# A change to a kernel

A Trainium2 kernel in Tile. Each change is traced through the code before it is run; then its result is given, and at the end why.

## The inputs

From the reference program:

~~~python
D_MODEL = 2048
BATCH = 1
SEQ = 512
DEPTH = 1
CTX_LEN = 256
GRID_W = 64
N_DIR = 2
MIX_WIDTH = D_MODEL
GLA_HEADS = 4
GLA_WIDTH = MIX_WIDTH // 2
GLA_DV = GLA_WIDTH // GLA_HEADS
GLA_DK = GLA_DV // 2
GLA_LR = 16
GLA_NORMALIZER = 16.0
MLSTM_HEADS = 4
MLSTM_WIDTH = MIX_WIDTH - GLA_WIDTH
MLSTM_DV = MLSTM_WIDTH // MLSTM_HEADS
MLSTM_DK = MLSTM_DV // 2
CHUNK = 64
D_FF = 128 * ((8 * D_MODEL // 3 + 127) // 128)
CONV_K = 3
EPS = 1e-6
PROJ_SIZES = (GLA_HEADS * GLA_DK, GLA_HEADS * GLA_DK, GLA_WIDTH, GLA_WIDTH, GLA_LR,
              MLSTM_HEADS * MLSTM_DK, MLSTM_HEADS * MLSTM_DK, MLSTM_WIDTH, MLSTM_WIDTH,
              N_DIR * 2 * MLSTM_HEADS)
PROJ_WIDTH = sum(PROJ_SIZES)
PROJ_SPLITS = tuple(int(s) for s in np.cumsum(PROJ_SIZES)[:-1])
kernel_name = 'hymba_gla_mlstm_convffn_prefix_block'
_drawn_inputs = setup_inputs
def setup_inputs(seed: int = 0) -> dict:
    key = jax.random.key(seed)
    ks = jax.random.split(key, 20)
    f32 = jnp.float32
    L = DEPTH
    def nrm(k, shape, s):
        return jax.random.normal(k, shape, f32) * s
    gate_base = jnp.array([0.0, 3.0], f32)[None, None, :, None]
    return {
        'x': nrm(ks[0], (BATCH, SEQ, D_MODEL), 1.0),
        'c': nrm(ks[1], (BATCH, D_MODEL), 1.0),
        'ctx': nrm(ks[2], (BATCH, CTX_LEN, D_MODEL), 1.0),
        'c_ctx': nrm(ks[3], (D_MODEL,), 1.0),
        'w_mod': nrm(ks[4], (L, D_MODEL, 6 * D_MODEL), D_MODEL ** -0.5),
        'b_mod': nrm(ks[5], (L, 6 * D_MODEL), 0.01),
        'g_norm1': 1.0 + nrm(ks[6], (L, D_MODEL), 0.05),
        'g_norm2': 1.0 + nrm(ks[7], (L, D_MODEL), 0.05),
        'w_in': nrm(ks[8], (L, D_MODEL, PROJ_WIDTH), D_MODEL ** -0.5),
        'gla_w_lr': nrm(ks[9], (L, N_DIR, GLA_LR, GLA_HEADS * GLA_DK), GLA_LR ** -0.5),
        'gla_b_lr': nrm(ks[10], (L, N_DIR, GLA_HEADS * GLA_DK), 0.1),
        'mlstm_b_gate': gate_base + nrm(ks[11], (L, N_DIR, 2, MLSTM_HEADS), 0.1),
        'gla_g_norm': 1.0 + nrm(ks[12], (L, GLA_DV), 0.05),
        'mlstm_g_norm': 1.0 + nrm(ks[13], (L, MLSTM_DV), 0.05),
        'w_out': nrm(ks[14], (L, MIX_WIDTH, D_MODEL), MIX_WIDTH ** -0.5),
        'w_up': nrm(ks[15], (L, D_MODEL, 2 * D_FF), D_MODEL ** -0.5),
        'conv_w': nrm(ks[16], (L, CONV_K, CONV_K, D_FF), 1.0 / CONV_K),
        'conv_b': nrm(ks[17], (L, D_FF), 0.01),
        'w_down': nrm(ks[18], (L, D_FF, D_MODEL), D_FF ** -0.5),
        'g_final': 1.0 + nrm(ks[19], (D_MODEL,), 0.05),
    }
def setup_inputs(seed=0):
    import zlib
    import numpy as np
    out = dict(_drawn_inputs(seed))
    spreads = {}
    factors = {'b_mod': 2.802,
     'gla_b_lr': 2.848,
     'gla_g_norm': 3.113,
     'mlstm_g_norm': 4.485,
     'conv_b': 21.515}
    for name, (base, spread) in spreads.items():
        noise = np.random.default_rng([zlib.crc32(name.encode()), seed]).standard_normal(out[name].shape)
        drawn = base * np.exp(spread * noise) if base else spread * noise
        out[name] = __import__('jax').numpy.asarray(drawn.astype(out[name].dtype))
    for name, factor in factors.items():
        out[name] = (out[name] * factor).astype(out[name].dtype)
    return out
~~~

## The kernel

This version passes the check below. Parts that the changes do not touch are left out, as marked.

~~~python
from contextlib import ExitStack, nullcontext
import numpy as np
import concourse.bacc as bacc
import concourse.bass as bass
import concourse.tile as tile
from concourse import mybir
from concourse._compat import with_exitstack
from concourse.bass_utils import run_bass_kernel_spmd
F32 = mybir.dt.float32
F32R = mybir.dt.float32r
U8 = mybir.dt.uint8
AF = mybir.ActivationFunctionType
ALU = mybir.AluOpType
PSUM = bass.MemoryType.PSUM
P = 128
D = 2048
KT = D // P
KP = KT // 2
T = 512
TJ = T // P
TC = 256
CJ = TC // P
H = 4
DK = 128
DV = 256
ROWS, GW = 8, 64
FF = 5504
NF = FF // P
EPS = 1e-6
SCALE = DK ** -0.5
DECAY = 1.0 / 16.0
LEVELS = [1, 2, 4, 8, 16, 32, 64]
QUADS = [4] * 10 + [3]
GROUPS = [[0, 1], [2, 3], [4, 5], [6, 7], [8, 9, 10]]
GLA_COLS = {"q": 0, "k": 512, "v": 1024, "g": 2048, "lr": 3072}
ML_COLS = {"q": 3088, "k": 3600, "v": 4112, "g": 5136, "lr": 6160}
C_ID, C_LS, C_US, C_SEG = (P * i for i in range(4))
C_SA = C_SEG + T
C_ONE = C_SA + 32
C_END = C_ONE + 1
def constants():
    c = np.zeros((P, C_END), np.float32)
    i = np.arange(P)
    c[:, C_ID : C_ID + P] = np.eye(P)
    c[:, C_LS : C_LS + P] = i[:, None] > i[None, :]
    c[:, C_US : C_US + P] = i[:, None] < i[None, :]
    c[:, C_SEG : C_SEG + T] = np.arange(T) % P > 0
    c[:, C_SA : C_SA + 32] = i[:, None] % 32 == np.arange(32)[None, :]
    c[:, C_ONE] = 1.0
    return c
def masks():
    m = np.zeros((P, len(LEVELS), P), np.float32)
    a, z = np.arange(P)[:, None], np.arange(P)[None, :]
    for n, b in enumerate(LEVELS):
        m[:, n, :] = (a // (2 * b) == z // (2 * b)) & (a // b != z // b)
    return m
@with_exitstack
def block_kernel(ctx: ExitStack, tc: tile.TileContext, a: dict, out: bass.AP):
    nc = tc.nc
    V, S, G, PE = nc.vector, nc.scalar, nc.gpsimd, nc.tensor
    def pool(stack, name, bufs=1, space=None):
        if space is None:
            return stack.enter_context(tc.tile_pool(name=name, bufs=bufs))
        return stack.enter_context(tc.tile_pool(name=name, bufs=bufs, space=space))
    def sub(o, x, y):
        V.tensor_tensor(out=o, in0=x, in1=y, op=ALU.subtract)
    def mul(o, x, y):
        V.tensor_tensor(out=o, in0=x, in1=y, op=ALU.mult)
    def add(o, x, y):
        V.tensor_tensor(out=o, in0=x, in1=y, op=ALU.add)
    def split(hi, lo, x):
        S.copy(hi, x)
        sub(lo, x, hi.bitcast(F32))
    pinned = [False]
    def mm(*args, **kw):
        ins = PE.matmul(*args, **kw)
        if pinned[0]:
            tc.keep_in_program_order(ins)
    def mm3(o, ah, al, bh, bl, start, stop, **kw):
        mm(o, ah, bh, start=start, stop=False, **kw)
        mm(o, ah, bl, start=False, stop=False, **kw)
        mm(o, al, bh, start=False, stop=stop, **kw)
    keep = pool(ctx, "keep")
    cst = keep.tile([P, C_END], F32, name="cst")
    cols = keep.tile([P, 148], F32, name="cols")
    msk = keep.tile([P, len(LEVELS), P], U8, name="msk")
    csil = keep.tile([P, KT], F32, name="csil")
    modc = {n: keep.tile([P, KT], F32, name=f"mod{n}") for n in (2, 3, 4, 5)}
    wraw = pool(ctx, "wraw", 4)
    whi = pool(ctx, "whi", 2)
    wlo = pool(ctx, "wlo", 2)
    actp = pool(ctx, "actp")
    yp = pool(ctx, "yp")
    psA = pool(ctx, "psA", 6, PSUM)
    psB = pool(ctx, "psB", 2, PSUM)
    def cc(off, n=P, p=P):
        return cst[0:p, off : off + n]
    ident = cc(C_ID)
    ones = cst[:, C_ONE : C_ONE + 1].to_broadcast([P, P])
    gn1, gn2, gnf, gnh = cols[:, 0:16], cols[:, 16:32], cols[:, 128:144], cols[:, 144:148]
    bmod = cols[:, 32:128]
    def acc(name, shape=(P, T)):
        return psA.tile(list(shape), F32, name=name, tag="acc")
    def psb(name, shape=(P, T)):
        return psB.tile(list(shape), F32, name=name, tag="psb")
    def ytile(k, name, shape=(P, T)):
        return yp.tile(list(shape), F32, name=name, tag=f"y{k}")
    def acttile(k, part, name):
        return actp.tile([P, T], F32R, name=name, tag=f"a{part}{k}")
    def rsqrt(v, t, o):
        S.activation(t, v, AF.Ln)
        S.activation(o, t, AF.Exp, scale=-0.5)
        mul(t, o, o)
        mul(t, t, v)
        V.tensor_scalar(out=t, in0=t, scalar1=-0.5, scalar2=1.5, op0=ALU.mult, op1=ALU.add)
        mul(o, o, t)
    def mean_eps(v, ps, n):
        V.tensor_scalar(out=v, in0=ps, scalar1=1.0 / n, scalar2=EPS, op0=ALU.mult, op1=ALU.add)
    fillers = []
    loads, rate = [0], [3]
    def load_split(src, name, n=2, w=512):
        raw = wraw.tile([P, n, w], F32, name=f"raw_{name}", tag="raw")
        hi = whi.tile([P, n, w], F32R, name=f"hi_{name}", tag="hi")
        lo = wlo.tile([P, n, w], F32R, name=f"lo_{name}", tag="lo")
        nc.sync.dma_start(raw, src)
        with tc.high_priority():
            split(hi, lo, raw)
        loads[0] += 1
        for _ in range(rate[0] + (loads[0] % 4 == 0)):
            if fillers:
                fillers.pop(0)()
        return hi, lo
    def unit(src, name, xh, xl, n=4):
        accs = [acc(f"{name}_{i}") for i in range(n)]
        for kp in range(KP):
            wh, wl = load_split(src[kp], f"{name}_{kp}", w=P * n)
            for i in range(n):
                for kk in range(2):
                    k = 2 * kp + kk
                    mm3(accs[i], wh[:, kk, P * i : P * i + P], wl[:, kk, P * i : P * i + P],
                        xh[k], xl[k], k == 0, k == KT - 1)
        return accs
    def mod_load(region, n):
        raws = []
        for q in range(4):
            raws.append((wraw if q == 3 else mraw).tile([P, 4, 256], F32, name=f"raw_m{region}_{n}_{q}", tag="raw"))
            nc.sync.dma_start(raws[q], a["w_mod1"][8 * region + n, q])
        return raws
    def mod_rows(region, n, raws):
        bank = psb(f"ps_m{region}_{n}")
        ps = bank[:, 0:256]
        for q in range(4):
            for g in range(4):
                mm(ps[32 * g : 32 * g + 32, :], cact[:, 4 * q + g, :], raws[q][:, g, :],
                   start=(q == 0), stop=(q == 3), skip_group_check=True)
        rows = tmp.tile([P, 256], F32, name=f"rows_m{region}_{n}", tag="rows")
        with tc.high_priority():
            S.copy(rows, ps)
        return bank, rows
    def mod_cols(region, n, bank, rows):
        pc = bank[:, 256:260].rearrange("p (b c) -> p b c", c=2)
        for b in range(2):
            mm(pc[:, b, :], rows[:, P * b : P * b + P], cc(C_SA, 2), start=True, stop=True)
        with tc.high_priority():
            for b in range(2):
                k = 2 * n + b
                if region == 1:
                    V.tensor_scalar(out=scol[:, k, :], in0=pc[:, b, :], scalar1=bp1[:, k : k + 1],
                                    scalar2=gn1[:, k : k + 1], op0=ALU.add, op1=ALU.mult)
                else:
                    V.tensor_scalar(out=shcol[:, k, :], in0=pc[:, b, :], scalar1=bmod[:, k : k + 1],
                                    scalar2=None, op0=ALU.add)
    def mod_chunk(region, n, k, parts):
        name = f"m{region}_{n}_{k}"
        raw = mod_tile("raw", k, name)
        nc.sync.dma_start(raw, a["w_mod2"][region - 2, n, k])
        if k == 0:
            parts += [mod_tile("sum", i, name) for i in range(2)]
        dv, po = parts
        c = csil[:, k : k + 1]
        with tc.high_priority():
            if k == 0:
                V.tensor_scalar(out=dv, in0=raw, scalar1=c, scalar2=None, op0=ALU.mult)
            elif k == 1:
                S.activation(po, raw, AF.Copy, scale=c)
            elif k % 2 == 0:
                V.scalar_tensor_tensor(out=dv, in0=raw, scalar=c, in1=dv, op0=ALU.mult, op1=ALU.add)
            else:
                S.activation(raw, raw, AF.Copy, scale=c)
                G.tensor_tensor(out=po, in0=po, in1=raw, op=ALU.add)
        if k == KT - 1:
            G.tensor_tensor(out=po, in0=po, in1=dv, op=ALU.add)
    def mod_end(region, n, parts):
        po = parts[1]
        ps = psb(f"mc{region}_{n}", (P, 4))
        for i in range(4):
            tc.keep_in_program_order(PE.matmul(ps[:, i : i + 1], po[:, P * i : P * i + P], cst[:, C_ONE : C_ONE + 1],
                                               start=True, stop=True))
        o = modc[region][:, 4 * n : 4 * n + 4]
        add(o, ps, bmod[:, 16 * region + 4 * n : 16 * region + 4 * n + 4])
        if region == 4:
            V.scalar_tensor_tensor(out=o, in0=o, scalar=1.0, in1=gn2[:, 4 * n : 4 * n + 4], op0=ALU.add, op1=ALU.mult)
    def mod_fillers(regions, lag):
        steps = []
        for region in regions:
            for n in range(4):
                parts = []
                for k in range(KT):
                    steps.append(lambda r=region, n=n, k=k, p=parts: mod_chunk(r, n, k, p))
                steps.append(lambda r=region, n=n, p=parts: mod_end(r, n, p))
        if lag == 0:
            for i in range(len(steps) - 1, 0, -1):
                if i % (KT + 1) == KT:
                    steps[i:i] = [lambda: None] * 10
        else:
            for i in range(KT, len(steps) - 1, KT + 1):
                end = steps.pop(i)
                steps.insert(i + lag, end)
        return steps
    def project_chunk(kp, wh, wl, o, g, first=0, last=KT - 1):
        ks = list(enumerate((2 * kp, 2 * kp + 1)))
        if g < 2:
            c = slice(P * g, P * g + P)
            for kk, k in ks:
                mm3(o, wh[:, kk, c], wl[:, kk, c], hx[0][k], hx[1][k], k == first, k == last)
        elif g < 4:
            for b in range(2):
                js = slice(P * (2 * g - 4 + b), P * (2 * g - 3 + b))
                for kk, k in ks:
                    mm3(o[:, b, :], hx[0][k][:, js], hx[1][k][:, js], wh[:, kk, 256:], wl[:, kk, 256:],
                        k == first and b == 0, k == last, skip_group_check=True)
        else:
            js = slice(P * (g - 4), P * (g - 3))
            for kk, k in ks:
                mm3(o, hc[0][k][:, js], hc[1][k][:, js], wh[:, kk, P:], wl[:, kk, P:], k == first, k == last)
    BANKS = [(P, T)] * 2 + [(P, 2, DV)] * 2 + [(P, DK + DV)] * 2
    def project(h):
        banks = [acc(f"a{h}_{g}", BANKS[g]) for g in range(6)]
        for kp in range(KP):
            wh, wl = load_split(a["w_heads"][h, kp], f"h{h}_{kp}")
            for g in range(6):
                project_chunk(kp, wh, wl, banks[g], g)
        return banks
    def early_group(kp, g, w, sums):
        ps = psb(f"a1_{kp}_{g}", BANKS[g])
        project_chunk(kp, *w, ps, g, 2 * kp, 2 * kp + 1)
        o = old = sums[g]
        if g < 4 and kp in (0, EARLY):
            pl, tag = (actp, f"ah{KT - 4 + g}") if kp == 0 else (yp, f"y{4 + g}")
            o = sums[g] = pl.tile(list(BANKS[g]), F32, name=f"e{kp}_{g}", tag=tag)
        scale = SCALE if g == 0 else 1.0
        with tc.high_priority():
            if kp == 0:
                S.activation(o, ps, AF.Copy, scale=scale)
            else:
                return V.scalar_tensor_tensor(out=o, in0=ps, scalar=scale, in1=old, op0=ALU.mult, op1=ALU.add).ins
    def project_first():
        banks = [acc(f"a0_{g}", BANKS[g]) for g in range(6)]
        sums = [None] * 4 + [early[:, j, :] for j in range(CJ)]
        for r in (1, 0):
            mod_cols(r, 0, *mod_rows(r, 0, mod_load(r, 0)))
        with tc.high_priority():
            modulate(0)
        w1 = load_split(a["w_heads"][1, 0], "h1_0")
        raws = {1: mod_load(1, 1), 0: mod_load(0, 1)}
        for kp in range(KP):
            for g in range(6):
                if kp == 0 and g == 2:
                    rows = mod_rows(1, 1, raws[1])
                if g == 5 and kp + 1 < KP:
                    rows = mod_rows(0, kp + 1, raws[0])
                ins = early_group(kp, g, w1, sums)
                if g == 2:
                    with tc.issue_after(ins) if kp else nullcontext():
                        w0 = load_split(a["w_heads"][0, kp], f"h0_{kp}")
                    if kp + 2 < KP:
                        raws[1] = mod_load(1, kp + 2)
                    if kp == 0:
                        mod_cols(1, 1, *rows)
            if kp + 1 < KP:
                mod_cols(0, kp + 1, *rows)
                modulate(kp + 1)
            for g in range(6):
                if g == 3 and kp + 2 < KP:
                    rows = mod_rows(1, kp + 2, raws[1])
                project_chunk(kp, *w0, banks[g], g)
                if g == 2 and kp + 1 < KP:
                    w1 = load_split(a["w_heads"][1, kp + 1], f"h1_{kp + 1}")
                    if kp + 2 < KP:
                        raws[0] = mod_load(0, kp + 2)
                if g == 3 and kp + 2 < KP:
                    mod_cols(1, kp + 2, *rows)
        return banks, sums
    st_h = ExitStack()
    states = pool(st_h, "states")
    glr = states.tile([48, T + TC], F32, name="glr")
    acol = states.tile([P, 2, CJ + TJ, H], F32, name="acol")
    thr = states.tile([P, 2, TJ, H], F32, name="thr")
    gccol = states.tile([P, 2, H], F32, name="gccol")
    wc = states.tile([P, 2, CJ, H], F32, name="wc")
    negg = states.tile([36, T], F32, name="negg")
    bg = states.tile([36, 2], F32, name="bg")
    st_hc = ExitStack()
    hcp = pool(st_hc, "hcp")
    hx = ([], [])
    hc = ([], [])
    EARLY = 4
    early = hcp.tile([P, CJ, DK + DV], F32, name="early")
    st_0 = ExitStack()
    xp = pool(st_0, "xp")
    tmp = pool(st_0, "tmp0", 2)
    mraw = pool(st_0, "mraw", 4)
    wsm = xp.tile([P, KT, 32], F32, name="wsm")
    cact = xp.tile([P, KT, 32], F32, name="cact")
    cv = xp.tile([P, 32], F32, name="cv")
    ce = xp.tile([P, 32], F32, name="ce")
    bp1 = xp.tile([P, KT], F32, name="bp1")
    scol = xp.tile([P, KT, 2], F32, name="scol")
    shcol = xp.tile([P, KT, 2], F32, name="shcol")
    ssum = xp.tile([P, T + TC], F32, name="ssum")
    nc.sync.dma_start(cv, a["cvec"])
    xl, xc = [], []
    for k in range(KT):
        xl.append(ytile(k, f"xl{k}"))
        xc.append(actp.tile([P, TC], F32, name=f"xc{k}", tag=f"al{k}"))
        nc.sync.dma_start(xl[k], a["xT"][k])
        nc.sync.dma_start(xc[k], a["ctxT"][k])
    nc.sync.dma_start(cst, a["consts"])
    nc.sync.dma_start(cols, a["cols"])
    S.preload_act_table_set("natural_log_exp_and_others")
    S.activation(ce, cv, AF.Exp, scale=-1.0)
    V.tensor_scalar(out=ce, in0=ce, scalar1=1.0, scalar2=None, op0=ALU.add)
    V.reciprocal(out=ce, in_=ce)
    V.memset(cact, 0.0)
    mul(csil, cv[:, 0:16], ce[:, 0:16])
    V.tensor_copy(cact[:, :, 0], csil)
    mul(cact[:, :, 1], cv[:, 16:32], ce[:, 16:32])
    for k in range(KT):
        sq = ssum if k == 0 else tmp.tile([P, T + TC], F32, name=f"sq_{k}", tag="sq")
        S.activation(sq[:, 0:T], xl[k], AF.Square)
        S.activation(sq[:, T:], xc[k], AF.Square)
        if k:
            add(ssum, ssum, sq)
    ss_l, ss_c = psb("ss_l"), psb("ss_c", (P, TC))
    PE.matmul(ss_l, ones, ssum[:, 0:T], start=True, stop=True)
    PE.matmul(ss_c, ones, ssum[:, T:], start=True, stop=True)
    V.tensor_scalar(out=bp1, in0=bmod[:, 16:32], scalar1=1.0, scalar2=None, op0=ALU.add)
    var = tmp.tile([P, T + TC], F32, name="var1", tag="sq")
    scr = tmp.tile([P, T + TC], F32, name="scr1", tag="sq")
    mean_eps(var[:, 0:T], ss_l, D)
    mean_eps(var[:, T:], ss_c, D)
    rstd = ssum
    rsqrt(var, scr, rstd)
    def modulate(n):
        for k in (2 * n, 2 * n + 1):
            mul(xc[k], xc[k], rstd[:, T:])
            mul(xl[k], xl[k], rstd[:, 0:T])
        for k in (2 * n, 2 * n + 1):
            V.tensor_scalar(out=xl[k], in0=xl[k], scalar1=scol[:, k, 0:1],
                            scalar2=shcol[:, k, 0:1], op0=ALU.mult, op1=ALU.add)
            V.tensor_scalar(out=xc[k], in0=xc[k], scalar1=scol[:, k, 1:2],
                            scalar2=shcol[:, k, 1:2], op0=ALU.mult, op1=ALU.add)
            hc[0].append(hcp.tile([P, TC], F32R, name=f"hch{k}"))
            hc[1].append(hcp.tile([P, TC], F32R, name=f"hcl{k}"))
            split(hc[0][k], hc[1][k], xc[k])
            hx[0].append(acttile(k, "h", f"hTh{k}"))
            hx[1].append(acttile(k, "l", f"hTl{k}"))
            split(hx[0][k], hx[1][k], xl[k])
    pinned[0] = True
    first, early_sums = project_first()
    pinned[0] = False
    nc.sync.dma_start(wsm, a["w_small"])
    nc.sync.dma_start(bg, a["b_gate"])
    mskf = mraw.tile([P, len(LEVELS), P], F32, name="mskf", tag="raw")
    nc.sync.dma_start(mskf, a["masks"])
    V.tensor_copy(msk, mskf)
    V.memset(glr, 1.0)
    gm = tmp.tile([P, T + TC], F32, name="gm", tag="sq")
    for c0, n, hs in ((0, T, hx), (T, TC, hc)):
        ps = psb(f"gm{c0}", (P, n))
        for k in range(KT):
            g = 32 * (k % 4)
            parts = [h[k].bitcast(F32) for h in hs]
            if hs is hx and not 4 <= k < 8:
                parts = [xl[k]]
            for i, part in enumerate(parts):
                PE.matmul(ps[g : g + 32, :], wsm[:, k, :], part, start=(k < 4 and i == 0),
                          stop=(k >= 12 and i == len(parts) - 1), skip_group_check=True)
        S.copy(gm[:, c0 : c0 + n], ps)
    for c0, n in ((0, T), (T, TC)):
        ps = psb(f"glr{c0}", (48, n))
        PE.matmul(ps[0:16, :], cc(C_SA, 16), gm[:, c0 : c0 + n], start=True, stop=True)
        PE.matmul(ps[32:48, :], cc(C_SA + 16, 16), gm[:, c0 : c0 + n], start=True, stop=True)
        V.tensor_copy(glr[0:16, c0 : c0 + n], ps[0:16, :])
        V.tensor_copy(glr[32:48, c0 : c0 + n], ps[32:48, :])
    st_0.close()
    st_2 = ExitStack()
    wk = pool(st_2, "work")
    wk2 = pool(st_2, "work2", 2)
    def wtile(name, tag, *shape):
        return wk.tile([P, *shape], F32, name=name, tag=tag)
    def evict(h, accs):
        ml = h >= H
        aq, ak, av, ac = accs[0], accs[1], accs[2:4], accs[4:6]
        qk = wtile(f"qk{h}", "qk", 2, T)
        v = wtile(f"v{h}", "v", TJ, DV + 2)
        kn = wtile(f"kn{h}", "kn", CJ, DK)
        vn = wtile(f"vn{h}", "vn", CJ, DV + 2)
        if ml:
            V.memset(v[:, :, DV:], 1.0)
            V.memset(vn[:, :, DV:], 1.0)
        with tc.high_priority():
            S.activation(qk[:, 0, :], aq, AF.Copy, scale=1.0 if ml else SCALE)
            S.activation(qk[:, 1, :], ak, AF.Copy, scale=SCALE if ml else 1.0)
# ... lines 415 to 420 left out
    def log_sigmoid(o, ps, t):
        S.activation(t, ps, AF.Abs)
        S.activation(t, t, AF.Exp, scale=-1.0)
        S.activation(t, t, AF.Ln, bias=1.0)
        V.scalar_tensor_tensor(out=o, in0=ps, scalar=0.0, in1=t, op0=ALU.min, op1=ALU.subtract)
    def finish(h, ob, ssq, yT):
        var = wtile(f"var{h}", "st1", TJ)
        scr = wtile(f"scr{h}", "st2", TJ)
        r = wtile(f"rs{h}", "st3", TJ)
        mean_eps(var, ssq, DV)
        rsqrt(var, scr, r)
        for j in range(TJ):
            V.tensor_scalar(out=ob[:, j, :], in0=ob[:, j, :], scalar1=r[:, j : j + 1], scalar2=None, op0=ALU.mult)
        for b in range(2):
            ps = psb(f"yt{h}_{b}")
            for j in range(TJ):
                PE.transpose(ps[:, P * j : P * j + P], ob[:, j, P * b : P * b + P], ident)
            g = 2 * (h // H) + b
            yT.append(ytile(2 * h + b, f"yT{2 * h + b}"))
            S.activation(yT[-1], ps, AF.Copy, scale=gnh[:, g : g + 1])
    def gla(h, pair, qk, v, kn, vn, yT):
        wlr = wk.tile([17, 2, DK], F32, name=f"wlr{h}", tag="wlr")
        nc.sync.dma_start(wlr, a["w_lr"][h])
        cla = ytile(13, f"cla{h}", (P, 2, CJ, DK))
        ct = ytile(15, f"ct{h}", (P, 2, CJ, DK))
        for d in range(2):
            ps = psb(f"cdec{h}{d}", (P, CJ, DK))
            for j in range(CJ):
                PE.matmul(ps[:, j, :], glr[0:17, T + P * j : T + P * j + P], wlr[:, d, :], start=True, stop=True)
            log_sigmoid(cla[:, d], ps, ct[:, d])
        ps = psb(f"csum{h}", (P, 2, CJ, DK))
        for d in range(2):
            tri = cc(C_LS) if d == 0 else cc(C_US)
            for j in range(CJ):
                more = j == d
                PE.matmul(ps[:, d, j, :], tri, cla[:, d, j, :], start=True, stop=not more)
                if more:
                    PE.matmul(ps[:, d, j, :], ones, cla[:, d, 1 - j, :], start=False, stop=True)
        kd = ytile(14, f"kd{h}", (P, 2, CJ, DK))
        S.activation(kd, ps, AF.Exp, scale=DECAY)
        for d in range(2):
            mul(kd[:, d], kd[:, d], kn)
        ps = psb(f"cst{h}", (P, 2, DV))
        for d in range(2):
            for j in range(CJ):
                PE.matmul(ps[:, d, :], kd[:, d, j, :], vn[:, j, 0:DV], start=(j == 0), stop=(j == CJ - 1))
        s0 = wtile(f"s0{h}", "state", 2, DV + 2)
        S.copy(s0[:, :, 0:DV], ps)
        la = wtile(f"la{h}", "la", 2, T)
        t = wtile(f"lt{h}", "tmp", 2, T)
        bt = [ytile(8 + d, f"bt{h}{d}") for d in range(2)]
        b2 = [ytile(10 + d, f"b2{h}{d}") for d in range(2)]
        seg = cc(C_SEG, T)
        for d in range(2):
            ps = psb(f"dec{h}{d}")
            PE.matmul(ps, wlr[:, d, :], glr[0:17, 0:T], start=True, stop=True)
            log_sigmoid(la[:, d], ps, t[:, d])
            o, x = bt[d], la[:, d]
            if d == 1:
                o, x = o[:, ::-1], x[:, ::-1]
            V.tensor_tensor_scan(out=o, data0=seg, data1=x, initial=0.0, op0=ALU.mult, op1=ALU.add)
        for d in range(2):
            order = list(range(TJ)) if d == 0 else list(range(TJ - 1, -1, -1))
            j = order[0]
            V.tensor_copy(b2[d][:, P * j : P * j + P], bt[d][:, P * j : P * j + P])
            for p, j in zip(order, order[1:]):
                e = P * p + P - 1 if d == 0 else P * p
                V.tensor_scalar(out=b2[d][:, P * j : P * j + P], in0=bt[d][:, P * j : P * j + P],
                                scalar1=b2[d][:, e : e + 1], scalar2=None, op0=ALU.add)
        sc = wtile(f"sc{h}", "la", 2, TJ, P)
        scd, sc1 = sc[:, 0], sc[:, 1]
        sc2 = [ytile(12 + i, f"sc2{h}{i}", (P, 2, 2 * P)) for i in range(2)]
        ps = psb(f"sd{h}", (P, TJ, P))
        for j in range(TJ):
            PE.matmul(ps[:, j, :], qk[1][:, P * j : P * j + P], qk[0][:, P * j : P * j + P], start=True, stop=True)
        V.scalar_tensor_tensor(out=scd, in0=ps, scalar=2.0, in1=ident.unsqueeze(1).to_broadcast([P, TJ, P]),
                               op0=ALU.mult, op1=ALU.mult)
        for lv, b in enumerate(LEVELS + [P, 2 * P]):
            src = bt if b < P else b2
            ex = wk2.tile([P, 2, T], F32, name=f"ex{h}_{lv}", tag="ex")
# ... lines 501 to 511 left out
            if pair:
                mul(ex, ex, pair[0])
            else:
                for i in range(2):
                    mul(ex[:, i, :], ex[:, i, :], qk[i])
            if b <= P:
                ps = psb(f"sl{h}_{lv}", (P, TJ, P))
                for i in range(TJ):
                    j = i if b < P else i ^ 1
                    PE.matmul(ps[:, i, :], ex[:, 1, P * i : P * i + P], ex[:, 0, P * j : P * j + P],
                              start=True, stop=True)
                if b < P:
                    V.copy_predicated(scd, msk[:, lv, :].unsqueeze(1).to_broadcast([P, TJ, P]), ps)
                else:
                    S.copy(sc1, ps)
            else:
                for half in range(2):
                    ps = psb(f"sl{h}_{lv}_{half}", (P, 2, 2 * P))
                    for ii in range(2):
                        i = 2 * half + ii
                        j0 = 2 * P * (1 - half)
                        PE.matmul(ps[:, ii, :], ex[:, 1, P * i : P * i + P], ex[:, 0, j0 : j0 + 2 * P],
                                  start=True, stop=True)
                    S.copy(sc2[half], ps)
        qi = wtile(f"qi{h}", "tmp", 2, T)
        for d in range(2):
            S.activation(qi[:, d, :], b2[d], AF.Exp, scale=DECAY)
        mul(qi, qi, qk[0].unsqueeze(1).to_broadcast([P, 2, T]))
        ssq = wtile(f"ssq{h}", "ssq", TJ)
        junk = wtile(f"junk{h}", "kn", DV)
        ob = wk2.tile([P, TJ, DV], F32, name=f"ob{h}", tag="ex")
        for j in range(TJ):
            po = psb(f"po{h}_{j}", (P, DV))
            js = slice(P * j, P * j + P)
            j2 = P * (j % 2)
# ... lines 547 to 550 left out
            for n, (l, r) in enumerate(parts):
                PE.matmul(po, l, r, start=(n == 0), stop=(n == len(parts) - 1))
            S.activation(junk, po, AF.Square, accum_out=ssq[:, j : j + 1])
            V.tensor_copy(ob[:, j, :], po)
        finish(h, ob, ssq, yT)
    def ml_gates():
        W = T + TC
        rows = [slice(32 * d, 32 * d + H) for d in range(2)]
        lat0, ctx0 = (TC, 0), (0, T)
        li = wk2.tile([36, W], F32, name="li", tag="ex")
        pf = wk2.tile([36, W], F32, name="pf", tag="ex")
        ab = wk.tile([36, W], F32, name="ab", tag="tmp")
        cum = wk.tile([36, W], F32, name="cum", tag="la")
# ... lines 564 to 566 left out
        for t, r in ((0, li), (1, pf)):
            for c0, n, at in ((0, T, lat0), (T, TC, ctx0)):
                ps = psb(f"pre{t}{c0}", (36, n))
                for d in range(2):
                    e = C_ID + 32 + 8 * d + 4 * t
                    PE.matmul(ps[rows[d], :], cst[32:48, e : e + H], glr[32:48, c0 : c0 + n], start=True, stop=True)
                for d in range(2):
                    V.tensor_scalar(out=r[rows[d], at[d] : at[d] + n], in0=ps[rows[d], :],
                                    scalar1=bg[rows[d], t : t + 1], scalar2=None, op0=ALU.add)
        log_sigmoid(pf, pf, ab)
        for d in range(2):
            o, x = cum[rows[d], :], pf[rows[d], :]
            if d == 1:
                o, x = o[:, ::-1], x[:, ::-1]
            V.tensor_tensor_scan(out=o, data0=x, data1=x, initial=0.0, op0=ALU.add, op1=ALU.bypass)
        sub(li, li, cum)
        gmx = pf
        for d in range(2):
            o, x = gmx[rows[d], :], li[rows[d], :]
            if d == 1:
                o, x = o[:, ::-1], x[:, ::-1]
            V.tensor_tensor_scan(out=o, data0=x, data1=x, initial=0.0, op0=ALU.max, op1=ALU.bypass)
        add(cum, cum, gmx)
        dg = wk.tile([36, H], F32, name="dg", tag="st1")
        for d in range(2):
            pa = psb(f"pa{d}", (P, CJ + 2 * TJ, H))
            e = cst[rows[d], C_ID + 32 * d : C_ID + 32 * d + H]
            for j in range(CJ + TJ):
                s = ctx0[d] + P * j if j < CJ else lat0[d] + P * (j - CJ)
                PE.transpose(pa[:, j, :], li[rows[d], s : s + P], e)
            for j in range(TJ):
                s = lat0[d] + P * j
                PE.transpose(pa[:, CJ + TJ + j, :], cum[rows[d], s : s + P], e)
            S.copy(acol[:, d], pa[:, 0 : CJ + TJ, :])
            S.activation(thr[:, d], pa[:, CJ + TJ :, :], AF.Exp, scale=-1.0)
            end = TC - 1 if d == 0 else T
            V.tensor_scalar(out=negg[rows[d], :], in0=gmx[rows[d], lat0[d] : lat0[d] + T], scalar1=-1.0,
                            scalar2=None, op0=ALU.mult)
            V.tensor_scalar(out=dg[rows[d], :], in0=e, scalar1=gmx[rows[d], end : end + 1], scalar2=None, op0=ALU.mult)
            pg = psb(f"pgc{d}", (P, H))
            PE.matmul(pg, cst[rows[d], C_ONE : C_ONE + 1].to_broadcast([H, P]), dg[rows[d], :], start=True, stop=True)
            V.tensor_copy(gccol[:, d, :], pg)
        for d in range(2):
# ... lines 610 to 612 left out
    def mlstm(h, _, qk, v, kn, vn, yT):
        hh = h - H
        q, k = qk
        kt = ytile(15, f"kt{h}", (P, 2, CJ, DK))
        for d in range(2):
            for j in range(CJ):
                V.tensor_scalar(out=kt[:, d, j, :], in0=kn[:, j, :], scalar1=wc[:, d, j, hh : hh + 1],
                                scalar2=None, op0=ALU.mult)
        c0 = wtile(f"c0{h}", "state", 2, DV + 2)
        for d in range(2):
            ps = psb(f"cst{h}{d}", (P, DV + 2))
            for j in range(CJ):
                PE.matmul(ps, kt[:, d, j, :], vn[:, j, :], start=(j == 0), stop=(j == CJ - 1))
            S.copy(c0[:, d, :], ps)
        qs = wtile(f"qs{h}", "tmp", 2, T)
        pd = []
        for d in range(2):
            rows = slice(32 * d, 32 * d + H)
            pg = psb(f"pg{h}{d}")
            PE.matmul(pg, cst[rows, C_ID + 32 * d + hh : C_ID + 32 * d + hh + 1].to_broadcast([H, P]), negg[rows, :],
                      start=True, stop=True)
            S.activation(qs[:, d, :], pg, AF.Exp, bias=gccol[:, d, hh : hh + 1])
            mul(qs[:, d, :], qs[:, d, :], q)
            ed = wk2.tile([P, 10 * P], F32, name=f"ed{h}{d}", tag="ex")
            at = 0
            spans = []
            for i in range(TJ):
                j0, j1 = (P * i, T) if d == 0 else (0, P * i + P)
                e = ed[:, at : at + j1 - j0]
                spans.append((e, j0, j1))
                at += j1 - j0
                S.activation(e, pg[:, j0:j1], AF.Exp, bias=acol[:, d, CJ + i, hh : hh + 1])
                blk = e[:, P * i - j0 : P * i - j0 + P]
                s = 1 if d == 0 else -1
                G.affine_select(out=blk, in_=blk, compare_op=ALU.is_ge, fill=0.0, base=0,
                                pattern=[[s, P]], channel_multiplier=-s)
            pd.append(spans)
        for i in range(TJ):
            ps = psb(f"s{h}{i}")
            PE.matmul(ps, k[:, P * i : P * i + P], q, start=True, stop=True)
            for d in range(2):
                e, j0, j1 = pd[d][i]
                mul(e, e, ps[:, j0:j1])
        ssq = wtile(f"ssq{h}", "ssq", TJ)
        junk = wtile(f"junk{h}", "kn", DV)
        ob = wtile(f"ob{h}", "la", TJ, DV)
        for j in range(TJ):
            for d in range(2):
                po = psb(f"po{h}_{j}{d}", (P, DV + 2))
                js = slice(P * j, P * j + P)
                PE.matmul(po, qs[:, d, js], c0[:, d, :], start=True, stop=False)
                rng = range(j + 1) if d == 0 else range(j, TJ)
                for i in rng:
                    e, j0, _ = pd[d][i]
                    PE.matmul(po, e[:, P * j - j0 : P * j - j0 + P], v[i], start=False, stop=(i == rng[-1]))
                dn = wtile(f"dn{h}_{j}{d}", f"dn{d}", 1)
                V.tensor_scalar(out=dn, in0=po[:, DV : DV + 1], scalar1=-1.0, scalar2=thr[:, d, j, hh : hh + 1],
# ... lines 670 to 696 left out
    def mod_tile(kind, i, name):
        pl, tag = (mraw2, "raw") if kind == "raw" else (accp, f"sum{i}")
        return pl.tile([P, T], F32, name=f"{kind}{i}_{name}", tag=tag)
    fillers += mod_fillers((2, 3, 4), 6)
    for g in range(4):
        accs = unit(a["w_gates"][g], f"ga{g}", *hx)
        for i in range(4):
            k = 4 * g + i
            sg = gp.tile([P, T], F32, name=f"sg{k}", tag="sg")
# ... lines 706 to 716 left out
    def residual(k, ps, gate, sl=slice(0, T)):
        xx = x2[k][:, sl]
        V.scalar_tensor_tensor(out=xx, in0=ps, scalar=gate[:, k : k + 1], in1=xx, op0=ALU.mult, op1=ALU.add)
    def square(k, sums, pl, tag, sl=slice(0, T)):
        n = sl.stop - sl.start
        first = not sums
        sq = pl.tile([P, n], F32, name=f"sq{tag}{k}", tag=f"{tag}s" if first else f"{tag}{k}" if k >= KT - 2 else tag)
        S.activation(sq, x2[k][:, sl], AF.Square)
        if first or k >= KT - 2:
            sums.append(sq)
        else:
            add(sums[0], sums[0], sq)
    def token_rstd(sums, pl, name, n=T):
        nj = n // P
        ps = psb(f"ps_{name}", (P, nj))
# ... lines 732 to 735 left out
        var, scr, r = (pl.tile([P, nj], F32, name=f"{t}_{name}", tag=t) for t in ("rs1", "rs2", "rs3"))
# ... lines 737 to 753 left out
    with tc.high_priority():
        for k in range(KT):
            t = gp.tile([P, T], F32, name=f"h2_{k}", tag="h2")
# ... lines 757 to 767 left out
    cwt = fp.tile([P, NF, 9], F32, name="cwt")
    cbt = fp.tile([P, NF], F32, name="cbt")
    nc.sync.dma_start(cwt, a["conv_w"])
    nc.sync.dma_start(cbt, a["conv_b"])
    pads = [fp.tile([P, ROWS + 2, GW + 2], F32, name=f"pad{i}") for i in range(4)]
# ... lines 773 to 775 left out
    def mod_tile(kind, i, name):
        tag = f"g{'hl'[i % 2]}{8 + i // 2 % 2 if kind == 'raw' else 10}"
        return fp.tile([P, T], F32, name=f"{kind}{i}_{name}", tag=tag)
    fillers += [lambda: None] * 28 + mod_fillers((5,), 0)
    rate[0] = 4
    def up_gate(q):
        accs = unit(a["w_up4"][2 * q] if q < 10 else a["w_up3"][0], f"ug{q}", *h2, n=QUADS[q])
        convs = []
        for i, ps in enumerate(accs):
# ... lines 785 to 787 left out
            t = tp.tile([P, T], F32, name=f"cv{f}", tag="cv")
# ... lines 789 to 799 left out
    def up_val(q, convs):
        accs = unit(a["w_up4"][2 * q + 1] if q < 10 else a["w_up3"][1], f"uv{q}", *h2, n=QUADS[q])
        for i, ps in enumerate(accs):
            f = 4 * q + i
            with tc.high_priority():
                mul(convs[i], convs[i], ps)
                gh = fp.tile([P, T], F32R, name=f"gh{f}", tag=f"gh{f % 8 if q < 10 else 8 + i}")
                gl = fp.tile([P, T], F32R, name=f"gl{f}", tag=f"gl{f % 8 if q < 10 else 8 + i}")
                split(gh, gl, convs[i])
            gs[f] = (gh, gl)
    def fspan(qs):
        return [f for q in qs for f in range(4 * q, 4 * q + QUADS[q])]
    def down_block(fs, blk):
        accs = [acc(f"dn{fs[0]}_{blk}_{i}") for i in range(4)]
        for p in range(0, len(fs), 2):
            pair = fs[p : p + 2]
            wh, wl = load_split(a["w_down"][blk][:, pair[0] : pair[0] + len(pair), :], f"d{pair[0]}_{blk}", n=len(pair))
            for i in range(4):
                for ff, f in enumerate(pair):
                    mm3(accs[i], wh[:, ff, P * i : P * i + P], wl[:, ff, P * i : P * i + P],
                        gs[f][0], gs[f][1], f == fs[0], f == fs[-1])
        with tc.high_priority():
            for i in range(4):
                residual(4 * blk + i, accs[i], modc[5])
# ... lines 824 to 843 left out
    for n, f in enumerate(fs):
        raw = wraw.tile([P, T], F32, name=f"raw_dl{f}", tag="raw")
# ... lines 846 to 850 left out
    for hf, sl in enumerate(halves):
# ... lines 852 to 859 left out
        with tc.high_priority():
# ... lines 861 to 864 left out
            r3s = fp.tile([P, T // 2], F32, name=f"r3s{hf}", tag=f"r3s{hf}")
            S.copy(r3s, r3)
            for k in range(0, KT, 2):
                o = actp.tile([P, 2, T // 2], F32, name=f"o{hf}_{k}", tag=f"a{'hl'[hf]}{11 + k // 4}" if k % 4 else f"a{'lh'[hf]}{11 + k // 4}")
# ... lines 869 to 880 left out
    def col(v):
        return v.reshape(-1, P).T
    def blocks(w, n):
        return w.reshape(-1, 2, P, n).transpose(0, 2, 1, 3)
# ... lines 885 to 898 left out
    for cols in (GLA_COLS, ML_COLS):
# ... lines 900 to 920 left out
def build(nc, arrays):
    ins = {k: nc.dram_tensor(f"in_{k}", v.shape, mybir.dt.from_np(v.dtype), kind="ExternalInput").ap()
           for k, v in arrays.items()}
    out = nc.dram_tensor("out_0", (KT, P, T), F32, kind="ExternalOutput").ap()
    with tile.TileContext(nc) as tc:
        block_kernel(tc, ins, out)
def kernel(**inputs):
    arrays = arrange(**{k: np.asarray(v) for k, v in inputs.items()})
    nc = bacc.Bacc("TRN2", target_bir_lowering=False, num_devices=1)
    build(nc, arrays)
    r = run_bass_kernel_spmd(nc, [{f"in_{k}": v for k, v in arrays.items()}], core_ids=[0])
    return r.results[0]["out_0"].reshape(D, T).T.reshape(1, T, D)
~~~

## The check

Each version is built for the chip and then run in the instruction-level simulator with its race detector on. The run must end, and the outputs must be finite and agree with the reference within bounds. A version can fail by a data race, a semaphore race, a deadlock, NaN or inf, wrong values, a read of memory that it has not written, or a refusal by the build. The simulator fills memory that was never written with NaN and refuses most reads of bytes that still belong to an earlier tile. Tile gives a tile its slot at its first write; tiles of one tag take their slots in the order in which the code first writes them, while other ready work may be reordered; a deadlock over slots is found when the kernel is built.

## Change 1, to the kernel above

~~~diff
--- before.py
+++ after.py
@@ -257,29 +257,49 @@
     def project_first():
         banks = [acc(f"a0_{g}", BANKS[g]) for g in range(6)]
         sums = [None] * 4 + [early[:, j, :] for j in range(CJ)]
+        stream_rstd(xl, rl, "l", T)
         for r in (1, 0):
             mod_cols(r, 0, *mod_rows(r, 0, mod_load(r, 0)))
-        with tc.high_priority():
-            modulate(0)
-        w1 = load_split(a["w_heads"][1, 0], "h1_0")
-        raws = {1: mod_load(1, 1), 0: mod_load(0, 1)}
-        for kp in range(KP):
+        w1, w0 = (load_split(a["w_heads"][h, 0], f"h{h}_0") for h in (1, 0))
+        for k in range(KT):
+            nc.sync.dma_start(xc[k], a["ctxT"][k])
+        nc.sync.dma_start(cst[:, 0:C_SA], a["consts"][:, 0:C_SA])
+        raws = {r: mod_load(r, 1) for r in (1, 0)}
+        with tc.high_priority():
+            modulate(0, "x")
+        for g in range(4):
+            early_group(0, g, w1, sums)
+        for g in range(4):
+            project_chunk(0, *w0, banks[g], g)
+        stream_rstd(xc, rc, "c", TC)
+        modulate(0, "c")
+        rows = mod_rows(1, 1, raws[1])
+        early_group(0, 4, w1, sums)
+        mod_cols(1, 1, *rows)
+        rows = mod_rows(0, 1, raws[0])
+        early_group(0, 5, w1, sums)
+        mod_cols(0, 1, *rows)
+        modulate(1, "xc")
+        w1 = load_split(a["w_heads"][1, 1], f"h1_1")
+        for r in (1, 0):
+            raws[r] = mod_load(r, 2)
+        project_chunk(0, *w0, banks[4], 4)
+        rows = mod_rows(1, 2, raws[1])
+        project_chunk(0, *w0, banks[5], 5)
+        mod_cols(1, 2, *rows)
+        for kp in range(1, KP):
             for g in range(6):
-                if kp == 0 and g == 2:
-                    rows = mod_rows(1, 1, raws[1])
                 if g == 5 and kp + 1 < KP:
                     rows = mod_rows(0, kp + 1, raws[0])
                 ins = early_group(kp, g, w1, sums)
                 if g == 2:
-                    with tc.issue_after(ins) if kp else nullcontext():
+                    with tc.issue_after(ins):
                         w0 = load_split(a["w_heads"][0, kp], f"h0_{kp}")
                     if kp + 2 < KP:
                         raws[1] = mod_load(1, kp + 2)
-                    if kp == 0:
-                        mod_cols(1, 1, *rows)
             if kp + 1 < KP:
                 mod_cols(0, kp + 1, *rows)
-                modulate(kp + 1)
+                modulate(kp + 1, "xc")
             for g in range(6):
                 if g == 3 and kp + 2 < KP:
                     rows = mod_rows(1, kp + 2, raws[1])
@@ -317,16 +337,14 @@
     bp1 = xp.tile([P, KT], F32, name="bp1")
     scol = xp.tile([P, KT, 2], F32, name="scol")
     shcol = xp.tile([P, KT, 2], F32, name="shcol")
-    ssum = xp.tile([P, T + TC], F32, name="ssum")
+    rstd = xp.tile([P, T + TC], F32, name="rstd")
     nc.sync.dma_start(cv, a["cvec"])
-    xl, xc = [], []
+    nc.sync.dma_start(cst[:, C_SA:], a["consts"][:, C_SA:])
+    nc.sync.dma_start(cols, a["cols"])
+    xl = [ytile(k, f"xl{k}") for k in range(KT)]
+    xc = [actp.tile([P, TC], F32, name=f"xc{k}", tag=f"al{k}") for k in range(KT)]
     for k in range(KT):
-        xl.append(ytile(k, f"xl{k}"))
-        xc.append(actp.tile([P, TC], F32, name=f"xc{k}", tag=f"al{k}"))
         nc.sync.dma_start(xl[k], a["xT"][k])
-        nc.sync.dma_start(xc[k], a["ctxT"][k])
-    nc.sync.dma_start(cst, a["consts"])
-    nc.sync.dma_start(cols, a["cols"])
     S.preload_act_table_set("natural_log_exp_and_others")
     S.activation(ce, cv, AF.Exp, scale=-1.0)
     V.tensor_scalar(out=ce, in0=ce, scalar1=1.0, scalar2=None, op0=ALU.add)
@@ -335,37 +353,39 @@
     mul(csil, cv[:, 0:16], ce[:, 0:16])
     V.tensor_copy(cact[:, :, 0], csil)
     mul(cact[:, :, 1], cv[:, 16:32], ce[:, 16:32])
-    for k in range(KT):
-        sq = ssum if k == 0 else tmp.tile([P, T + TC], F32, name=f"sq_{k}", tag="sq")
-        S.activation(sq[:, 0:T], xl[k], AF.Square)
-        S.activation(sq[:, T:], xc[k], AF.Square)
-        if k:
-            add(ssum, ssum, sq)
-    ss_l, ss_c = psb("ss_l"), psb("ss_c", (P, TC))
-    PE.matmul(ss_l, ones, ssum[:, 0:T], start=True, stop=True)
-    PE.matmul(ss_c, ones, ssum[:, T:], start=True, stop=True)
     V.tensor_scalar(out=bp1, in0=bmod[:, 16:32], scalar1=1.0, scalar2=None, op0=ALU.add)
-    var = tmp.tile([P, T + TC], F32, name="var1", tag="sq")
-    scr = tmp.tile([P, T + TC], F32, name="scr1", tag="sq")
-    mean_eps(var[:, 0:T], ss_l, D)
-    mean_eps(var[:, T:], ss_c, D)
-    rstd = ssum
-    rsqrt(var, scr, rstd)
-    def modulate(n):
+    def stream_rstd(xs, o, name, n):
+        for k in range(KT):
+            sq = o if k == 0 else tmp.tile([P, n], F32, name=f"sq_{name}{k}", tag="sq")
+            S.activation(sq, xs[k], AF.Square)
+            if k:
+                add(o, o, sq)
+        ps = psb(f"ss_{name}", (P, n))
+        mm(ps, ones, o, start=True, stop=True)
+        var = tmp.tile([P, n], F32, name=f"var_{name}", tag="sq")
+        scr = tmp.tile([P, n], F32, name=f"scr_{name}", tag="sq")
+        mean_eps(var, ps, D)
+        rsqrt(var, scr, o)
+    rl, rc = rstd[:, 0:T], rstd[:, T:]
+    def modulate(n, streams):
         for k in (2 * n, 2 * n + 1):
-            mul(xc[k], xc[k], rstd[:, T:])
-            mul(xl[k], xl[k], rstd[:, 0:T])
+            if "x" in streams:
+                mul(xl[k], xl[k], rl)
+            if "c" in streams:
+                mul(xc[k], xc[k], rc)
         for k in (2 * n, 2 * n + 1):
-            V.tensor_scalar(out=xl[k], in0=xl[k], scalar1=scol[:, k, 0:1],
-                            scalar2=shcol[:, k, 0:1], op0=ALU.mult, op1=ALU.add)
-            V.tensor_scalar(out=xc[k], in0=xc[k], scalar1=scol[:, k, 1:2],
-                            scalar2=shcol[:, k, 1:2], op0=ALU.mult, op1=ALU.add)
-            hc[0].append(hcp.tile([P, TC], F32R, name=f"hch{k}"))
-            hc[1].append(hcp.tile([P, TC], F32R, name=f"hcl{k}"))
-            split(hc[0][k], hc[1][k], xc[k])
-            hx[0].append(acttile(k, "h", f"hTh{k}"))
-            hx[1].append(acttile(k, "l", f"hTl{k}"))
-            split(hx[0][k], hx[1][k], xl[k])
+            if "x" in streams:
+                V.tensor_scalar(out=xl[k], in0=xl[k], scalar1=scol[:, k, 0:1],
+                                scalar2=shcol[:, k, 0:1], op0=ALU.mult, op1=ALU.add)
+                hx[0].append(acttile(k, "h", f"hTh{k}"))
+                hx[1].append(acttile(k, "l", f"hTl{k}"))
+                split(hx[0][k], hx[1][k], xl[k])
+            if "c" in streams:
+                V.tensor_scalar(out=xc[k], in0=xc[k], scalar1=scol[:, k, 1:2],
+                                scalar2=shcol[:, k, 1:2], op0=ALU.mult, op1=ALU.add)
+                hc[0].append(hcp.tile([P, TC], F32R, name=f"hch{k}"))
+                hc[1].append(hcp.tile([P, TC], F32R, name=f"hcl{k}"))
+                split(hc[0][k], hc[1][k], xc[k])
     pinned[0] = True
     first, early_sums = project_first()
     pinned[0] = False
~~~

### Trace

1. The diff, in order.
 - `project_first` head: calls `stream_rstd(xl, rl, "l", T)` (tag `sq`, one `psb` bank). Both `w1` and `w0` are then loaded (`raw`, `hi`, `lo`).
 - Sixteen DMAs into `xc[k]` (actp, tag `al{k}`) and the DMA into `cst[:, 0:C_SA]` move inside `project_first`.
 - Chunk 0 is unrolled: `modulate(0, "x")`, groups 0 to 3 of both heads, `stream_rstd(xc, rc, "c", TC)`, `modulate(0, "c")`, then groups 4 and 5 interleaved with region rows and columns.
 - The loop starts at `kp = 1`; the `nullcontext` and the two `kp == 0` branches go.
 - Set-up: `ssum` becomes `rstd`. `cst[:, C_SA:]` and `cols` load early. The `xl` and `xc` tiles are declared in lists.
 - `stream_rstd` replaces the joint statistics code, with squares of width `n`.
 - `modulate` takes a stream string. Its `x` part now creates `hTh{k}` and `hTl{k}` before the `c` part has run.

2. Names and the constants. `stream_rstd`, `rl`, `rc` and `modulate` are bound before `first, early_sums = project_first()` runs, so the closures resolve. Before the second constants DMA the code needs `ones` (column `C_ONE`) and `cc(C_SA, 2)`; both lie in `cst[:, C_SA:]`. `ident`, the triangles and `C_SEG` lie below `C_SA` and are read only after `project_first`. `bp1` needs `cols`, which is loaded earlier. Every byte has a writer before its reader.

3. The latent statistics. With `k = 0`, `sq = o`, so the square writes `rl` directly. For k = 1..15 a fresh `sq` is added in. Then `mm(ps, ones, o, ...)` sums over partitions, `mean_eps` reads `ps`, and `rsqrt(var, scr, o)` overwrites `o` after the matmul has read it. Tile tracks that write after read. The `sq` tag has 2 slots: 15 squares rotate, then `var` and `scr` take them. The later `gm` of `T + TC` sets the slot size. Values match the earlier formula, since columns 0:T and T: never mixed.

4. Weights. `whi` and `wlo` have 2 slots. `h1_0` and `h0_0` fill them. `h1_1` is written after `early_group(0, 5, w1, sums)`, the last reader of `h1_0`. `h0_1` is written after `early_group(1, 2, ...)`, and `project_chunk(0, *w0, banks[5], 5)` comes earlier in the code, so `h0_0` is free by then. The generator over `(1, 0)` assigns head 1 to `w1` and head 0 to `w0`, as their users expect. This rotation holds.

5. Modulation rows. The `raws` for n = 1 are loaded in both regions, then consumed by `mod_rows(1, 1, ...)` and `mod_rows(0, 1, ...)` before `modulate(1, "xc")`. Region 1, n = 2 is consumed and put into columns before the loop; region 0, n = 2 is consumed at kp = 1, g = 5. `mod_cols(0, 2, ...)` precedes `modulate(2, "xc")`. For kp = 3 (middle) the loop body is the old one; for kp = 7 the conditions `kp + 1 < KP` and `kp + 2 < KP` stop the modulation loads. `scol` and `shcol` are complete for each chunk used.

6. Tag `al0`. The `xc` list gives `actp.tile([P, TC], F32, name=f"xc{k}", tag=f"al{k}")`. The helper gives `actp.tile([P, T], F32R, name=name, tag=f"a{part}{k}")`, and `modulate` calls `acttile(k, "l", f"hTl{k}")`, so `hTl0` also has tag `al0`. `actp = pool(ctx, "actp")` has 1 buffer. So `xc0` and `hTl0` share one slot. Which is first written first, and when is it released?

7. First writes on `al0`, in code order: `nc.sync.dma_start(xc[k], a["ctxT"][k])` at k = 0, then `split(hx[0][k], hx[1][k], xl[k])` within `modulate(0, "x")`. So `xc0` holds the slot and `hTl0` must wait for the last accessor of `xc0`. Those accessors are the square in `stream_rstd(xc, ...)`, `mul(xc[k], xc[k], rc)`, the `V.tensor_scalar` on `xc[k]`, and `split(hc[0][k], hc[1][k], xc[k])`, all in code after groups 0 to 3 of both heads. In the old code the `hc` split of a given k stood ahead of that k's `hTl` split, so the release came first. `high_priority` on `modulate(0, "x")` cannot help: priority does not free the slot.

8. Could the scheduler simply hoist the context work before `hTl0`? The square and the adds on `xc` can be hoisted. The `mul` by `rc` needs `rc`, which needs `mean_eps(var, ps, D)`, which needs `mm(ps, ones, o, ...)` on tile `ss_c`. That matmul goes through `mm` while `pinned[0]` is True, so `tc.keep_in_program_order(ins)` applies and it stays behind the matmuls of `early_group(0, 0..3)` and `project_chunk(0, ..., 0..3)`. Those read `hx[1][0]`, that is `hTl0`, as the third product of `mm3` (`al`/`bl`).

9. The loop closes: `hTl0` waits for `xc0` to be released; `xc0` waits for `modulate(0, "c")`; that waits for `rc`; `rc` waits for the `ss_c` matmul; that waits for the group 0 matmul, which reads `hTl0`. The same holds at k = 1 on `al1`.

10. Does the loop depend on what the pin does exactly? A second edge exists without it. Tag `psb` has 2 slots, first written in code order: `ss_l`, `m1_0`, `m0_0`, `a1_0_0`, `a1_0_1`, `a1_0_2`, `a1_0_3`, `ss_c`. `ss_c` needs the slot of `a1_0_2`, which is freed only by the evacuation of a group whose matmuls read `hTl0`. `ss_c` is blocked either way, on every schedule.

11. Remaining places. `early_group(0, g)` for g < 4 puts its sums in `ah12` to `ah15`, which hold no tile yet. For g = 4, 5 it writes `early[:, j, :]`. The banks of `project_chunk(0, ...)` start at `k == first`, and each group of chunk 0 is still issued once before chunk 1. No other fault appears there.

12. Weighing. The slot cycle on `al0`/`al1` is certain, closed by both the program-order pin and the `psb` rotation. It blocks the build's scheduling before any value can be computed, so races or wrong numbers cannot be met earlier. The forecast is a deadlock over slots, found when the kernel is built.

Verdict before the run: it deadlocks (chance of passing: 3 in 100).

### Result

The version deadlocked.

~~~text
DeadlockException: Deadlock detected!
Tile hTl0_352 (needed by I-354, InstTensorTensor from kernel.py::66) is waiting for a slot of tag 'al0' of pool 'actp' (bufs=1); all of that tag's slots are held by xc0_137.
Tile hTl1_357 (needed by I-359, InstTensorTensor from kernel.py::66) is waiting for a slot of tag 'al1' of pool 'actp' (bufs=1); all of that tag's slots are held by xc1_138.
Tile raw_m0_1_1_342 (needed by I-343, InstDMACopy from kernel.py::147) is waiting for a slot of tag 'raw' of pool 'mraw' (bufs=4); all of that tag's slots are held by raw_m0_1_0_340, raw_m1_1_0_332, raw_m1_1_1_334, raw_m1_1_2_336.
Tile raw_m0_2_3_619 (needed by I-620, InstDMACopy from kernel.py::147) is waiting for a slot of tag 'raw' of pool 'wraw' (bufs=4); all of that tag's slots are held by raw_h1_1_599, raw_m0_1_3_346, raw_m1_1_3_338, raw_m1_2_3_611.
Tile hi_h1_1_600 (needed by I-603, InstTensorCopy from kernel.py::72) is waiting for a slot of tag 'hi' of pool 'whi' (bufs=2); all of that tag's slots are held by hi_h0_0_310, hi_h1_0_304.
If the tiles on a line above must be live at the same time, raise bufs= for their tag or give some of them another tag.
  line 950, in kernel: build(nc, arrays)
  line 945, in build: with tile.TileContext(nc) as tc:
~~~

## Trying a fix

Steps 6 to 10 found it: I-354 and I-359, the `sub` writes of `hTl0_352` and `hTl1_357`, await `al0` and `al1`, held by `xc0_137` and `xc1_138`. Chunk 0 of `xc` needs other slots. `modulate` has the same inverted order for later chunks, so its context block goes first.

~~~diff
--- before.py
+++ after.py
@@ -343,5 +343,5 @@
     nc.sync.dma_start(cols, a["cols"])
     xl = [ytile(k, f"xl{k}") for k in range(KT)]
-    xc = [actp.tile([P, TC], F32, name=f"xc{k}", tag=f"al{k}") for k in range(KT)]
+    xc = [actp.tile([P, TC], F32, name=f"xc{k}", tag=f"al{k}" if k > 1 else f"ah{10 + k}") for k in range(KT)]
     for k in range(KT):
         nc.sync.dma_start(xl[k], a["xT"][k])
@@ -375,4 +375,10 @@
                 mul(xc[k], xc[k], rc)
         for k in (2 * n, 2 * n + 1):
+            if "c" in streams:
+                V.tensor_scalar(out=xc[k], in0=xc[k], scalar1=scol[:, k, 1:2],
+                                scalar2=shcol[:, k, 1:2], op0=ALU.mult, op1=ALU.add)
+                hc[0].append(hcp.tile([P, TC], F32R, name=f"hch{k}"))
+                hc[1].append(hcp.tile([P, TC], F32R, name=f"hcl{k}"))
+                split(hc[0][k], hc[1][k], xc[k])
             if "x" in streams:
                 V.tensor_scalar(out=xl[k], in0=xl[k], scalar1=scol[:, k, 0:1],
@@ -381,10 +387,4 @@
                 hx[1].append(acttile(k, "l", f"hTl{k}"))
                 split(hx[0][k], hx[1][k], xl[k])
-            if "c" in streams:
-                V.tensor_scalar(out=xc[k], in0=xc[k], scalar1=scol[:, k, 1:2],
-                                scalar2=shcol[:, k, 1:2], op0=ALU.mult, op1=ALU.add)
-                hc[0].append(hcp.tile([P, TC], F32R, name=f"hch{k}"))
-                hc[1].append(hcp.tile([P, TC], F32R, name=f"hcl{k}"))
-                split(hc[0][k], hc[1][k], xc[k])
     pinned[0] = True
     first, early_sums = project_first()
~~~

`hTl0` and `hTl1` now find empty slots. `xc0` and `xc1` borrow `ah10` and `ah11`, idle until `modulate(5, "xc")` and clear of the early sums in `ah12` to `ah15`; no space is added. The `raw` and `hi` waits in the message hang on matmuls behind `ss_c`, so they should clear too. The remaining risk is a slot cycle in `mraw`, `wraw` or `psb` that the first one hid; recounting their rotations shows none. Chance of passing: 88 in 100.

The patched version passed the check.

The run confirms that the build and check accept the patched version, which was not run on a chip. The new tags for `xc0` and `xc1` cure the fault and keep change 1 whole. They give up only the independence of `hTh10` and `hTh11`, which now wait for those two tiles. The swap in `modulate` is a precaution that no run tested alone, so its need is not proven. The printed lines show no other place to mend.

## Why change 1 failed

The deciding rule, from the code, the slot rule of the check and the message: the release of a slot must not depend on the tile that waits for that slot.

The message prints the slot waits; the path through `ss_c` is read from the code. The old kernel had the same tags, but a joint `rstd` finished before any `modulate`, so `xc0` could be released without `hTl0`.

On a chip. The build stops while the instructions are being ordered, so no program exists and nothing reaches a chip.

The trace in hindsight. The forecast was right. Steps 6 to 9 decided it.

Step 8 is false in one detail: "as the third product of `mm3`". For groups 0 and 1 `hx[1][k]` is `bl`, read by the second product; groups 2 and 3 read it as `al`, in the third. The dependency stands either way.

Step 8's use of `keep_in_program_order` rests on what the builder does with it; step 10 supplied a path through the `psb` slots that does not need it. Its order holds, with `ss_c` eighth, but it names the slot too narrowly: with two slots, `ss_c` may take the one freed by `a1_0_2` or by `a1_0_3`. The matmuls of both read `hTl0`, so the cycle stands. No step rested on left-out lines, and the trace named no second fault. The rest of change 1 stands in the patched version, apart from the order of the two blocks in `modulate`.

To carry over. When a change delays the last use of a tile, list the tiles that share its tag and check that the release for which a later tile waits does not itself need that later tile, through data, kept program order or other slots.
